# A change to a kernel

A Trainium2 kernel in raw Bass. Each change is traced through the code before it is run; then its result is given, and at the end why.

## The inputs

From the reference program:

~~~python
D_MODEL = 2048
BATCH = 1
SEQ = 1024
DEPTH = 1
MIX_WIDTH = D_MODEL
LRU_WIDTH = MIX_WIDTH // 2
LRU_BLOCKS = 8
LRU_BLOCK_DIM = LRU_WIDTH // LRU_BLOCKS
CONV_WIDTH = 4
LRU_C = 8.0
ATT_WIDTH = MIX_WIDTH - LRU_WIDTH
ATT_HEADS = 8
HEAD_DIM = ATT_WIDTH // ATT_HEADS
KV_LATENT = 256
IDX_HEADS = 16
IDX_DIM = 64
INDEX_TOPK = 256
Q_BLOCK = 128
REL_BUCKETS = 32
REL_MAX_DIST = 128
EPS = 1e-6
IN_SIZES = (
    LRU_WIDTH,
    LRU_WIDTH,
    ATT_HEADS * HEAD_DIM,
    KV_LATENT,
    ATT_WIDTH,
    IDX_HEADS * IDX_DIM,
    IDX_DIM,
    IDX_HEADS,
)
IN_COLS = sum(IN_SIZES)
IN_SPLITS = tuple(int(v) for v in np.cumsum(IN_SIZES)[:-1])
kernel_name = "hymba_rglru_dsa_hybrid"
_drawn_inputs = setup_inputs
def setup_inputs(seed: int = 0) -> dict:
    key = jax.random.key(seed)
    ks = jax.random.split(key, 20)
    f32 = jnp.float32
    nrm = lambda k, shape, scale: jax.random.normal(k, shape, f32) * scale
    a0 = jax.random.uniform(ks[9], (DEPTH, LRU_WIDTH), f32, 0.9, 0.999)
    s0 = a0 ** (1.0 / LRU_C)
    lam = jnp.log(s0) - jnp.log1p(-s0)
    return {
        "x": nrm(ks[0], (BATCH, SEQ, D_MODEL), 1.0),
        "norm_g": 1.0 + nrm(ks[1], (DEPTH, D_MODEL), 0.02),
        "w_in": nrm(ks[2], (DEPTH, D_MODEL, IN_COLS), D_MODEL ** -0.5),
        "conv_w": nrm(ks[3], (DEPTH, CONV_WIDTH, LRU_WIDTH), CONV_WIDTH ** -0.5),
        "conv_b": nrm(ks[4], (DEPTH, LRU_WIDTH), 0.01),
        "lru_wa": nrm(ks[5], (DEPTH, LRU_BLOCKS, LRU_BLOCK_DIM, LRU_BLOCK_DIM), LRU_BLOCK_DIM ** -0.5),
        "lru_ba": nrm(ks[6], (DEPTH, LRU_WIDTH), 0.01),
        "lru_wx": nrm(ks[7], (DEPTH, LRU_BLOCKS, LRU_BLOCK_DIM, LRU_BLOCK_DIM), LRU_BLOCK_DIM ** -0.5),
        "lru_bx": nrm(ks[8], (DEPTH, LRU_WIDTH), 0.01),
        "lru_lambda": lam,
        "ckv_norm_g": 1.0 + nrm(ks[10], (DEPTH, KV_LATENT), 0.02),
        "idx_k_norm_g": 1.0 + nrm(ks[11], (DEPTH, IDX_DIM), 0.02),
        "idx_k_norm_b": nrm(ks[12], (DEPTH, IDX_DIM), 0.01),
        "w_uk": nrm(ks[13], (DEPTH, ATT_HEADS, HEAD_DIM, KV_LATENT), HEAD_DIM ** -0.5),
        "w_uv": nrm(ks[14], (DEPTH, ATT_HEADS, KV_LATENT, HEAD_DIM), KV_LATENT ** -0.5),
        "w_out": nrm(ks[15], (DEPTH, MIX_WIDTH, D_MODEL), MIX_WIDTH ** -0.5),
        "rel_bias": nrm(ks[16], (REL_BUCKETS, ATT_HEADS), 0.5),
        "final_norm_g": 1.0 + nrm(ks[17], (D_MODEL,), 0.02),
    }
def setup_inputs(seed=0):
    import zlib
    import numpy as np
    out = dict(_drawn_inputs(seed))
    spreads = {}
    factors = {'norm_g': 4.841,
     'conv_b': 10.77,
     'lru_ba': 64.0,
     'lru_bx': 64.0,
     'ckv_norm_g': 8.0,
     'idx_k_norm_g': 8.0,
     'idx_k_norm_b': 8.0,
     'final_norm_g': 8.002}
    for name, (base, spread) in spreads.items():
        noise = np.random.default_rng([zlib.crc32(name.encode()), seed]).standard_normal(out[name].shape)
        drawn = base * np.exp(spread * noise) if base else spread * noise
        out[name] = __import__('jax').numpy.asarray(drawn.astype(out[name].dtype))
    for name, factor in factors.items():
        out[name] = (out[name] * factor).astype(out[name].dtype)
    return out
~~~

## The kernel

This version passes the check below. Parts that the changes do not touch are left out, as marked.

~~~python
import math
from contextlib import ExitStack
import concourse.bass as bass
from concourse import mybir
F32 = mybir.dt.float32
F32R = mybir.dt.float32r
BF16 = mybir.dt.bfloat16
ALU = mybir.AluOpType
ACT = mybir.ActivationFunctionType
AX = mybir.AxisListType
ds = bass.ds
P = 128
D = 2048
S = 1024
KT = D // P
QB = S // P
LRU = 1024
G = LRU // P
CONV = 4
NH = 8
HD = 128
C = 256
CT = C // P
IH = 16
ID = 64
# ... lines 26 to 30 left out
COL_XA, COL_GA, COL_Q, COL_CKV, COL_GB, COL_QI, COL_KI = 0, 1024, 2048, 3072, 3328, 4352, 5376
KW = ID + IH
PIECES = 4
PK = KT // PIECES
# ... lines 35 to 40 stand in the diff
FULL = sum((q + 1) * P for q in range(QB))
OFF = [P * q * (q + 1) // 2 for q in range(QB)]
# ... lines 43 to 46 left out
ROUNDS = TOPK // 8
BR = 3 * P
OC = 512
OCH = D // OC
OPK = 2
OP = KT // OPK
HALF_T = 4
def off(q):
    return OFF[q] - OFF[FIRST_SCORED]
class Tally:
    def __init__(self, sem):
        self.sem, self.base, self.n = sem, 0, 0
    def did(self, ins):
        ins.then_inc(self.sem, 1)
        self.n += 1
        return self.base + self.n
    def now(self):
        return self.base + self.n
    def enter(self, i, per):
        self.start, self.per = self.base + self.n, per
        self.base, self.n = self.start + i * per, 0
    def leave(self, count):
        assert self.n == self.per, (self.n, self.per)
        self.base, self.n = self.start + count * self.per, 0
def layer(nc, a, out):
# ... lines 72 to 75 left out
    c_d = nc.dram_tensor("c_dram", [CT, P, S], F32).ap()
    wk_d = nc.dram_tensor("wuk_dram", [NH, P, CT, HD], F32).ap()
# ... lines 78 to 80 left out
    with ctx:
        def sem(name):
            return ctx.enter_context(nc.semaphore(name))
        def alloc(stack):
            return lambda name, shape, dt=F32: stack.enter_context(nc.sbuf_tensor(name, shape, dt))
        sb = alloc(ctx)
        hT_hi = sb("hT_hi", [P, KT, S], F32R)
        hT_lo = sb("hT_lo", [P, KT, S], F32R)
        ident = sb("ident", [P, P])
# ... lines 90 to 92 left out
        lru_p = par_t[:, CONV * G:(CONV + 4) * G].rearrange("p (k g) -> p k g", g=G)
        c_g = par_t[:, PARS - 4:PARS - 2]
        k_gb = par_t[0:ID, PARS - 2:PARS]
        decay = sb("decay", [P, 2, G])
# ... lines 97 to 103 stand in the diff
        ph = ExitStack()
        sbp = alloc(ph)
        w_raw = sbp("w_raw", [P, PIECES, PK, P])
        w_hi = sbp("w_hi", [P, PIECES, PK, P], F32R)
# ... lines 108 to 119 stand in the diff
        p0.close()
        scores = sbp("scores", [P, SCORED])
        pb = ExitStack()
        sB = alloc(pb)
# ... lines 124 to 137 left out
        stack_a0 = sB("stack_a0", [P, S], F32R)
        stack_b0 = sB("stack_b0", [P, S], F32R)
        relu = [sB(f"relu{i}", [P, S]) for i in range(2)]
        stack_a, stack_b = [stack_a0, stack_a1], [stack_b0, stack_b1]
# ... lines 142 to 152 stand in the diff
        mask = sC("mask", [P, FULL], BF16)
        pc.close()
        ph.close()
        ph = ExitStack()
        s3 = alloc(ph)
# ... lines 158 to 167 stand in the diff
        tb = [s3(f"tb{i}", [P, 2 * P]) for i in range(2)]
        yf = s3("yf", [P, 2 * P])
        before = 4 * (CT * S + 6 * S + 21 * P + 14 * 2 * P + 4 * P + 4 * CT * HD + 4 * P + 2 * P)
        assert before == mask_at
        s3("mask_kept", [P, FULL], BF16)
        yl_raw = s3("yl_raw", [P, NT])
        pT = [pT0, pT1]
        ph.close()
        ph = ExitStack()
# ... lines 177 to 185 stand in the diff
        ph.close()
        PS = [ctx.enter_context(nc.psum_tensor(f"ps{i}", [P, S], F32)) for i in range(4)]
        PJ, X = PS[0:2], PS[2:4]
# ... lines 189 to 197 left out
        small_in = sem("small_in")
        small_tp = sem("small_tp")
        small_cp = sem("small_cp")
# ... lines 201 to 203 left out
        bias_st = sem("bias_st")
        wuk_in = sem("wuk_in")
        wuk_tp = sem("wuk_tp")
# ... lines 207 to 213 stand in the diff
        h_hi = sem("h_hi")
        h_lo = sem("h_lo")
        w_in_s = [sem(f"w_in{j}") for j in range(PIECES)]
        w_hi_s = sem("w_hi_s")
        w_lo_s = sem("w_lo_s")
        w_used = sem("w_used")
        pj_free = [sem("pj_free0"), sem("pj_free1")]
# ... lines 221 to 235 left out
        c_st = sem("c_st")
# ... lines 237 to 247 left out
        i_sig = sem("i_sig")
# ... lines 249 to 251 left out
        root = sem("root")
        y_lru = sem("y_lru_s")
        y_st = sem("y_st")
        d_sig = sem("d_sig")
        q_st = sem("q_st")
        gate_st = sem("gate_st")
        mask_s = sem("mask_s")
        c_ld = sem("c_ld")
# ... lines 260 to 266 left out
        ro_mm = sem("ro_mm")
# ... lines 268 to 274 left out
        p_cp = sem("p_cp")
# ... lines 276 to 281 left out
        res_in = sem("res_in")
# ... lines 283 to 288 left out
        out_st = sem("out_st")
        act_step = sem("act_step")
        dve_step = sem("dve_step")
        pool_step = sem("pool_step")
        def cols(t0, step=0, i=0):
# ... lines 294 to 299 left out
        def _(sp):
            def weights(t, c0, n=P):
# ... lines 302 to 312 stand in the diff
                               ("lru_lambda", G, P), ("ckv_norm_g", CT, P), ("idx_k_norm_g", 1, ID),
                               ("idx_k_norm_b", 1, ID)]:
                v = a[name][0]
# ... lines 316 to 327 stand in the diff
            weights(T_QI + 1, COL_QI + P)
            weights(T_QI + 2, COL_QI + 2 * P)
            sp.wait_ge(c_done, 4 * CT)
            for t in range(CT):
                sp.dma_start(c_d[t], c_sb[:, t, :]).then_inc(c_st, 16)
# ... lines 333 to 346 left out
            with sp.Fori(1, G) as g:
                lru_loads(g)
                sp.wait_ge(y_lru, g + 1)
                sp.dma_start(yl_d[ds(g - 1, 1)].rearrange("o p s -> (o p) s"), sg[:, :]).then_inc(y_st, 16)
                gate_loads(g)
            def att_loads(h):
                weights(T_ATT + 2 * h, COL_Q + h * P)
                weights(T_ATT + 1 + 2 * h, COL_GB + h * P)
            def att_stores(h):
                sp.wait_ge(pj_free[1], h + T_ATT // 2 + 2)
                sp.dma_start(q_d[ds(h, 1)].rearrange("o p s -> (o p) s"), av[:, :]).then_inc(q_st, 16)
                sp.wait_ge(pj_free[0], h + (T_ATT + 1) // 2 + 2)
                sp.dma_start(gate_d[ds(h, 1)].rearrange("o p s -> (o p) s"), rg[:, :]).then_inc(gate_st, 16)
# ... lines 360 to 377 stand in the diff
                             ).then_inc(kv_ld[p], 16)
            def qb_loads(h, p):
                sp.dma_start(qT[p][:, :], q_d[ds(h, 1)].rearrange("o p s -> (o p) s")).then_inc(qb_ld[p], 16)
                src = bias_d[ds(h, 1), P - 1:P - 1 + P * (BR - 1)].rearrange("o (p m) -> (o p) m", p=P)[:, 0:2 * P]
                sp.dma_start(tb[p][:, :], src).then_inc(qb_ld[p], 16)
# ... lines 383 to 387 left out
            def head_loads(h, p):
                sp.wait_ge(kv_mm_s, 4 * h - 4)
                kv_loads(h, p)
# ... lines 391 to 399 stand in the diff
                head_loads(i * 2 + 1, 1)
            v_out = w_out.rearrange("(j k p) e -> j p k e", j=OP, p=P)
# ... lines 402 to 406 left out
            sp.wait_ge(kv_mm_s, 4 * NH)
            out_weights(0, 0, range(2))
            sp.wait_ge(lg_used, 8 * (NH - 1))
            out_weights(0, 0, [2])
            tail_loads(NH - 1)
            sp.wait_ge(lg_used, 8 * NH)
            out_weights(0, 0, [3])
            sp.wait_ge(y_att, 4 * NH + 1)
# ... lines 415 to 426 stand in the diff
            out_weights(0, 0, range(4, OP))
            with sp.Fori(1, OCH) as c:
# ... lines 429 to 431 left out
            sp.wait_ge(out_st, 16 * HALF_T)
# ... lines 433 to 436 left out
            sp.wait_ge(out_st, 16 * 2 * HALF_T)
        @block.gpsimd
        def _(pool):
            nc.gpsimd.sem_inc(w_lo_s, PIECES)
            nc.gpsimd.sem_inc(wo_lo_s, 4)
            step = Tally(pool_step)
            nc.gpsimd.memset(ident[:, :], 0.0).then_inc(pool_step, 1)
            nc.gpsimd.memset(causal[:, :], 0.0).then_inc(pool_step, 1)
            pool.wait_ge(pool_step, 2)
            nc.gpsimd.affine_select(out=ident[:, :], in_=ident[:, :], compare_op=ALU.not_equal, fill=1.0,
# ... lines 447 to 458 stand in the diff
                    nc.gpsimd.tensor_tensor(w_lo[:, j, :, 0:n], w_raw[:, j, :, 0:n],
                                            w_hi[:, j, :, 0:n].bitcast(F32), ALU.subtract).then_inc(w_lo_s, 1)
            low(T_KW, KW)
# ... lines 462 to 468 stand in the diff
                    pool.dma_start(gate[:, r % 2, :], gate_d[ds(h, 1), :, 2 * r * P:2 * (r + 1) * P].rearrange(
                        "o p s -> (o p) s")).then_inc(gate_ld[r % 2], 16)
            pool.wait_ge(p_tp, 8 * NH + 3)
            with pool.Fori(0, 2 * OCH) as c:
                for j in range(OP):
                    pool.wait_ge(wo_hi_s, 8 * c + j + 1)
                    nc.gpsimd.tensor_tensor(wo_lo[:, j % 2, :, :], wo_raw[:, j % 4, :, :],
                                            wo_hi[:, j % 2, :, :].bitcast(F32), ALU.subtract).then_inc(wo_lo_s, 1)
        @block.scalar
        def _(act):
            nc.scalar.sem_inc(ix_relu, 2)
            nc.scalar.sem_inc(pj_free[0], 1)
            nc.scalar.sem_inc(pj_free[1], 1)
            nc.scalar.sem_inc(p_cp, 4)
            nc.scalar.sem_inc(o_sq, 1)
            nc.scalar.sem_inc(i_sig, 1)
            nc.scalar.sem_inc(y_st, 16)
            nc.scalar.sem_inc(q_st, 16)
# ... lines 487 to 529 stand in the diff
                    act.wait_ge(w_used, 4 * t + j + 1)
                    nc.scalar.activation(w_hi[:, j, :, 0:n], w_raw[:, j, :, 0:n], ACT.Copy).then_inc(w_hi_s, 1)
# ... lines 532 to 538 stand in the diff
            act.wait_ge(w_used, done(1))
            nc.scalar.activation(c_sb[:, 0, :], PJ[1][:, :], ACT.Copy).then_inc(pj_free[1], 1)
            act.wait_ge(pj_free[1], 2)
            nc.scalar.activation(c_sq[:, 0, :], c_sb[:, 0, :], ACT.Square).then_inc(c_sq_s, 1)
            act.wait_ge(k_dev, 1)
            nc.scalar.activation(k_t[:, :], kw_sb[0:ID, :], ACT.Square).then_inc(k_sq, 1)
            high(3)
            act.wait_ge(w_used, done(2))
            nc.scalar.activation(c_sb[:, 1, :], PJ[0][:, :], ACT.Copy).then_inc(pj_free[0], 1)
            act.wait_ge(pj_free[0], 3)
            nc.scalar.activation(c_sq[:, 1, :], c_sb[:, 1, :], ACT.Square).then_inc(c_sq_s, 1)
            act.wait_ge(k_var, 1)
            nc.scalar.activation(k_t[:, :], X[1][0:ID, :], ACT.Sqrt, bias=eps[0:ID, :]).then_inc(k_sd, 1)
            act.wait_ge(k_nrm, 1)
            nc.scalar.activation(k_t[:, :], kw_sb[0:ID, :], ACT.Identity, scale=k_gb[:, 0:1],
                                 bias=k_gb[:, 1:2]).then_inc(k_ln, 1)
            act.wait_ge(k_ln, 1)
            nc.scalar.activation(ki_hi[0:ID, :], k_t[:, :], ACT.Copy).then_inc(k_ln, 1)
            nc.scalar.activation(ki_hi[ID:P, :], k_t[:, :], ACT.Copy).then_inc(k_ln, 1)
# ... lines 558 to 561 left out
            nc.scalar.activation(c_rs[:, :], X[1][:, :], ACT.Sqrt, bias=eps[:, :]).then_inc(c_sd, 1)
            act.wait_ge(ki_done, 2)
            act.wait_ge(w_tp, 1)
            def stacks(t, par):
                act.wait_ge(w_used, done(t))
                act.wait_ge(ix_mm, t * UNITS - UNITS * (T_QI - 1))
                nc.scalar.activation(stack_a[par][0:ID, :], PJ[par][0:ID, :], ACT.Copy).then_inc(st_hi, 1)
                nc.scalar.activation(stack_b[par][ID:P, :], PJ[par][ID:P, :], ACT.Copy).then_inc(st_hi, 1)
# ... lines 570 to 591 left out
            with act.Fori(0, G) as g:
# ... lines 593 to 597 left out
                nc.scalar.activation(xc[:, :], PJ[1][:, :], ACT.Identity, scale=conv_w[:, CONV - 1, ds(g, 1)],
                                     bias=par(0)).then_inc(xc0, 1)
                high(g * 2 + (T_LRU + 2))
                act.wait_ge(gates_mm, g + 2)
                nc.scalar.activation(rg[:, :], X[0][:, :], ACT.Sigmoid, bias=par(1)).then_inc(r_sig, 1)
                nc.scalar.activation(ig[:, :], X[1][:, :], ACT.Sigmoid, bias=par(2)).then_inc(i_sig, 1)
                act.wait_ge(y_st, 16 * g + 16)
                nc.scalar.activation(sg[:, :], PJ[0][:, :], ACT.Sigmoid).then_inc(g_sig, 1)
# ... lines 606 to 608 left out
                act.wait_ge(act_step, s)
                nc.scalar.activation(rg[:, :], av[:, :], ACT.Square).then_inc(a_sq, 1)
                act.wait_ge(one_m, g + 1)
                nc.scalar.activation(th[:, :], th[:, :], ACT.Sqrt).then_inc(root, 1)
                step.leave(G)
            act.wait_ge(y_lru, G + 1)
            def att(h, last):
                high(h * 2 + (T_ATT + 1))
                act.wait_ge(w_used, h * 8 + done(T_ATT))
                act.wait_ge(q_st, h * 16 + 16)
                nc.scalar.activation(av[:, :], PJ[1][:, :], ACT.Copy, scale=-HD ** -0.5).then_inc(pj_free[1], 1)
                if not last:
                    high(h * 2 + (T_ATT + 2))
# ... lines 622 to 628 stand in the diff
                for k in range(2):
                    act.wait_ge(kv_mm_s, 4 * h + 2 * part + k + 1)
                    src = X[1][:, k * NT:(k + 1) * NT]
# ... lines 632 to 635 left out
                    nc.scalar.activation(dst, src, ACT.Copy).then_inc(kv_cp, 1)
            def softexp(h, q):
                act.wait_ge(lg_used, 8 * h + q + 1)
                nc.scalar.activation(prob[q], prob[q], ACT.Exp, scale=-1.0,
                                     bias=sums[:, q, 0:1], accum_out=sums[:, q, 1:2]).then_inc(p_exp, 1)
            def p_copy(h, q):
                act.wait_ge(p_tp, 8 * h + q + 4)
                if q % 2 == 0:
                    act.wait_ge(ro_mm, 4 * h + q // 2 + 3)
                nc.scalar.activation(pT[(q // 2) % 2][:, 0:q + 1, (q % 2) * P:(q % 2) * P + P],
                                     LG[q][:, 0:(q + 1) * P].rearrange("p (t s) -> p t s", s=P),
# ... lines 647 to 657 stand in the diff
                        kv(h + 1, 1 - p, 1)
                    if q in (4, 6):
                        k = q // 2 - 2
                        act.wait_ge(yl_ld, 32 * h + 16 * k + 16)
                        nc.scalar.activation(hT_hi[:, ds(h, 1), k * NT:(k + 1) * NT],
                                             yl_raw[:, :].rearrange("p (o s) -> p o s", o=1), ACT.Copy
                                             ).then_inc(yl_hi, 1)
            kv(0, 0, 0)
            kv(0, 0, 1)
            softexp(0, 0)
            softexp(0, 1)
            with act.Fori(0, 3) as i:
                act_head(i * 2, 0)
                act_head(i * 2 + 1, 1)
            act_head(6, 0)
            act_head(7, 1, last=True)
            def out_high(cg, js):
                for j in js:
                    act.wait_ge(wo_in[j % 4], 32 * cg + 16 * (j // 4) + 16)
                    act.wait_ge(wo_used, 8 * cg + j + 1)
                    nc.scalar.activation(wo_hi[:, j % 2, :, :], wo_raw[:, j % 4, :, :], ACT.Copy
                                         ).then_inc(wo_hi_s, 1)
            def squares(cg, c):
# ... lines 681 to 687 stand in the diff
                nc.scalar.activation(fstat[:, 1, :], fstat[:, 0, :], ACT.Sqrt, scale=1.0 / D, bias=eps[:, :]
                                     ).then_inc(f_sd, 1)
# ... lines 690 to 703 left out
        def _(pe):
# ... lines 705 to 707 left out
            nc.tensor.sem_inc(gates_mm, 1)
            nc.tensor.sem_inc(p_tp, 3)
# ... lines 710 to 737 stand in the diff
                    pe.wait_ge(w_lo_s, 4 * t + j + 1 + PIECES)
                    for k in range(PK):
                        kt = j * PK + k
                        for n in range(2):
                            o = PJ[par][0:m, n * NT:(n + 1) * NT]
                            hi, lo = hT_hi[:, kt, n * NT:(n + 1) * NT], hT_lo[:, kt, n * NT:(n + 1) * NT]
                            whi, wlo = w_hi[:, j, k, 0:m], w_lo[:, j, k, 0:m]
                            end = kt == KT - 1
                            nc.tensor.matmul(o, wlo, hi, start=(kt == 0), stop=False)
                            nc.tensor.matmul(o, whi, lo, start=False, stop=False)
                            last = nc.tensor.matmul(o, whi, hi, start=False, stop=end)
                        if k == PK - 1:
                            last.then_inc(w_used, 1)
                        if between:
# ... lines 752 to 757 stand in the diff
                last = nc.tensor.matmul(X[0][0:ID, n * NT:(n + 1) * NT], ones_k[:, :],
# ... lines 759 to 778 left out
            def score(t, par, turn, ms, first=False):
                for m in ms:
# ... lines 781 to 783 left out
                    if m == 0:
                        pe.wait_ge(pj_free[par], turn + 2)
# ... lines 786 to 807 left out
            with pe.Fori(0, G) as g:
                project_tile(g * 2 + T_LRU, 1, g + T_LRU // 2)
                project_tile(g * 2 + (T_LRU + 1), 0, g + (T_LRU + 1) // 2)
                pe.wait_ge(pj_free[1], g + T_LRU // 2 + 2)
                pe.wait_ge(gw_in, g * 32 + 32)
                pe.wait_ge(i_sig, g + 1)
                for k in range(2):
                    for n in range(2):
# ... lines 816 to 822 stand in the diff
                if part == 0:
# ... lines 824 to 872 left out
            def pe_head(h, p, turn_next, last=False):
                for q in range(QB):
# ... lines 875 to 880 left out
                        logits(h, q + AHEAD, p, None)
# ... lines 882 to 890 stand in the diff
                    last = nc.tensor.matmul(X[1][:, k * NT:(k + 1) * NT], wk[0][:, t, :],
# ... lines 892 to 897 stand in the diff
            with pe.Fori(0, 3) as i:
# ... lines 899 to 904 left out
            def out_chunk(cg, th, u):
                for j in range(OP):
                    pe.wait_ge(wo_lo_s, 8 * cg + j + 5)
                    for q in range(HALF_T):
                        if j == 0:
                            pe.wait_ge(o_add, 4 * cg + q + 1)
                        tok = slice((th * HALF_T + q) * P, (th * HALF_T + q + 1) * P)
# ... lines 912 to 921 left out
            pe.wait_ge(y_att, 4 * NH + 1)
            pe.wait_ge(yl_lo, 1 + 2 * G)
# ... lines 924 to 928 left out
        def _(dve):
            nc.vector.sem_inc(h_lo, 4)
# ... lines 931 to 936 left out
            step = Tally(dve_step)
            tt, stt = nc.vector.tensor_tensor, nc.vector.scalar_tensor_tensor
            def chain(ins):
                dve.wait_ge(dve_step, step.did(ins))
            def hold():
                nc.vector.memset(pause[:, :], 0.0)
# ... lines 943 to 973 stand in the diff
            dve.wait_ge(consts, 1)
            for q in range(FIRST_SCORED, QB):
                s = step.did(nc.vector.tensor_copy(scores[:, off(q) + q * P:off(q) + (q + 1) * P], causal[:, :]))
            dve.wait_ge(dve_step, s)
            dve.wait_ge(small_cp, 1)
# ... lines 979 to 981 left out
            tt(sp_t[:, 0, :], sp_t[:, 4, :], lam, ALU.min).then_inc(sp_in, 1)
            dve.wait_ge(k_mean, 1)
            tt(kw_sb[0:ID, :], kw_sb[0:ID, :], X[0][0:ID, :], ALU.subtract).then_inc(k_dev, 1)
            dve.wait_ge(k_sd, 1)
            chain(nc.vector.reciprocal(k_t[:, :], k_t[:, :]))
            tt(kw_sb[0:ID, :], kw_sb[0:ID, :], k_t[:, :], ALU.mult).then_inc(k_nrm, 1)
            dve.wait_ge(w_tp, 1)
            nc.vector.tensor_scalar(w_nat[:, :, :], X[0][:, 0:QB * IH].rearrange("p (q h) -> p q h", h=IH),
                                    IH ** -0.5 * ID ** -0.5, None, ALU.mult).then_inc(w_nat_s, 1)
            dve.wait_ge(k_ln, 3)
            tt(ki_lo[0:ID, :], k_t[:, :], ki_hi[0:ID, :].bitcast(F32), ALU.subtract).then_inc(ki_done, 1)
            tt(ki_lo[ID:P, :], k_t[:, :], ki_hi[0:ID, :].bitcast(F32), ALU.subtract).then_inc(ki_done, 1)
# ... lines 994 to 1011 left out
            def norm_latent(j):
                tok = slice(j * S // 4, (j + 1) * S // 4)
# ... lines 1014 to 1042 left out
            def top_rounds(n):
                for _ in range(n):
                    for q in range(FIRST_SCORED, QB):
                        found = step.did(nc.vector.max(top8[:, q, :], scores[:, off(q):off(q) + (q + 1) * P]))
                    dve.wait_ge(dve_step, found)
                    hold()
                    for q in range(FIRST_SCORED, QB):
                        left = scores[:, off(q):off(q) + (q + 1) * P]
                        marked = step.did(nc.vector.match_replace(left, top8[:, q, :], left, TAKEN))
                    dve.wait_ge(dve_step, marked)
                    hold()
            per = ROUNDS // (G + NH)
            with dve.Fori(0, G) as g:
# ... lines 1056 to 1058 left out
                for n in (1, 2, 3):
# ... lines 1060 to 1063 left out
                    else:
                        tap.then_inc(pj_free[1], 1)
                top_rounds(per)
                dve.wait_ge(a_sq, g + 1)
                stt(th[:, :], rg[:, :], 1.0, th[:, :], ALU.add, ALU.mult).then_inc(one_m, 1)
                dve.wait_ge(i_sig, g + 2)
                chain(tt(ig[:, :], ig[:, :], xc[:, :], ALU.mult))
                dve.wait_ge(g_sig, g + 1)
                tt(sg[:, :], PJ[0][:, :], sg[:, :], ALU.mult).then_inc(pj_free[0], 1)
                dve.wait_ge(root, g + 1)
                chain(nc.vector.memset(th[:, 0:1], 1.0))
                chain(tt(ig[:, :], ig[:, :], th[:, :], ALU.mult))
                chain(nc.vector.tensor_tensor_scan(rg[:, :], av[:, :], ig[:, :], 0.0, ALU.mult, ALU.add))
# ... lines 1077 to 1089 stand in the diff
            nc.vector.memset(mask[:, P:2 * P], 0.0)
            nc.vector.tensor_scalar(mask[:, 0:P], causal[:, :], NEG / 2, BIG, ALU.is_lt, ALU.mult)
# ... lines 1092 to 1097 stand in the diff
                if q == 0:
                    dve.wait_ge(qb_ld[p], turn * 32 + 32)
# ... lines 1100 to 1107 left out
            def normalise(h, q):
                dve.wait_ge(p_exp, 8 * h + q + 1)
                chain(nc.vector.reciprocal(sums[:, q, 2:3], sums[:, q, 1:2]))
                nc.vector.tensor_scalar(prob[q], prob[q], sums[:, q, 2:3], None, ALU.mult).then_inc(p_norm, 1)
            def gated(h, r):
# ... lines 1113 to 1115 left out
                tok = slice(2 * r * P, 2 * (r + 1) * P)
                tt(yf[:, :], X[1][:, (r % 2) * NT:(r % 2) * NT + 2 * P], gate[:, r % 2, :], ALU.mult).then_inc(o_used, 1)
# ... lines 1118 to 1122 left out
            def dve_head(h, p, turn, last=False):
                for q in range(QB):
# ... lines 1125 to 1134 left out
                    if q in (4, 6):
# ... lines 1136 to 1138 left out
                        tt(hT_lo[piece], yl_raw[:, :].rearrange("p (o s) -> p o s", o=1),
                           hT_hi[piece].bitcast(F32), ALU.subtract).then_inc(yl_lo, 1)
# ... lines 1141 to 1153 left out
            dve.wait_ge(y_att, 4 * NH + 1)
            def add_residual(cg, c, u):
                for q in range(HALF_T):
                    if q < HALF_T - 1:
# ... lines 1158 to 1164 stand in the diff
                dve.wait_ge(res_in, 64 * (th_ + 1))
                with dve.Fori(0, OCH // 2) as i:
                    for u in range(2):
                        add_residual(i * 2 + (OCH * th_ + u), i * 2 + u, u)
                dve.wait_ge(o_sq, HALF_T * OCH * (th_ + 1) + 1)
                nc.vector.reduce_sum(fstat[:, 0, :], ssq[:, :, :], AX.X).then_inc(f_tot, 1)
# ... lines 1171 to 1177 stand in the diff
    dist = np.maximum(2 * P - 1 - np.arange(BR), 0)
# ... lines 1179 to 1202 left out
~~~

## The check

Each version is built for the chip and then run in the instruction-level simulator with its race detector on. The run must end, and the outputs must be finite and agree with the reference within bounds. A version can fail by a data race, a semaphore race, a deadlock, NaN or inf, wrong values, a read of memory that it has not written, or a refusal by the build. The simulator fills memory that was never written with NaN and refuses most reads of bytes that still belong to an earlier tile. The race detector takes semaphore waits and drains, with what follows from them, as order. Queue order serves between TensorE's matmuls and transposes, except in the row-tile case below; on another engine it does not order a compute instruction's write after an earlier compute instruction's read, whatever the distance. It also counts as data races, when nothing orders them, two engines on one PSUM bank and 32-partition quadrant, reads included; two matmuls from different row tiles of one tiling mode into one bank and quadrant; and two Pool instructions in which different Q7 cores both read or both write the same 16 partitions, the cores being counted from each operand's start partition. A wait on an engine's compute instruction covers its earlier compute instructions. Most reads of SBUF or PSUM bytes last written under another tensor's name are refused, padding included.

## Change 1, to the kernel above

~~~diff
--- before.py
+++ after.py
@@ -35,6 +35,7 @@
 T_KW, T_C, T_QI, T_LRU, T_ATT = 0, 1, 3, 11, 27
 TILES = 43
 PARS = (CONV + 4) * G + CT + 2
+XB = 4
 AHEAD = 3
 FIRST_SCORED = TOPK // P
 UNITS = 2 * (QB - FIRST_SCORED)
@@ -97,7 +98,7 @@
         sp_t = sb("sp_t", [P, 5, G])
         eps = sb("eps", [P, 1])
         pause = sb("pause", [P, 1])
-        stat = sb("stat", [P, 8])
+        stat = sb("stat", [P, 12])
         w_nat = sb("w_nat", [P, QB, IH])
         top8 = sb("top8", [P, QB, 8])
         sums = sb("sums", [P, QB, 3])
@@ -108,12 +109,10 @@
         w_lo = sbp("w_lo", [P, PIECES, PK, P], F32R)
         p0 = ExitStack()
         s0 = alloc(p0)
-        xin = s0("xin", [P, 2, D])
+        xin = s0("xin", [P, XB, D])
         g_bc = s0("g_bc", [P, D])
-        junk = s0("junk", [P, 2, D], BF16)
+        junk = s0("junk", [P, D], BF16)
         par_rows = s0("par_rows", [PARS, P])
-        wuk = s0("wuk", [P, NH, C])
-        wuk_t = s0("wuk_tr", [P, NH * CT, HD])
         onehot = s0("onehot", [BUCKETS, BR])
         rel = s0("rel", [BUCKETS, NH])
         bias_sb = s0("bias_sb", [NH, BR])
@@ -142,11 +141,20 @@
         pb.close()
         pc = ExitStack()
         sC = alloc(pc)
-        xc = sC("xc", [P, S])
         rg = sC("rg", [P, S])
-        th = sC("th", [P, S])
         av = sC("av", [P, S])
         ig = sC("ig", [P, S])
+        pu = ExitStack()
+        sU = alloc(pu)
+        wuk = sU("wuk", [P, NH, C])
+        wuk_t0 = sU("wuk_t0", [P, NH * CT // 2, HD])
+        pu.close()
+        pu = ExitStack()
+        wuk_t1 = alloc(pu)("wuk_t1", [P, NH * CT // 2, HD])
+        pu.close()
+        wuk_t = [wuk_t0, wuk_t1]
+        xc = sC("xc", [P, S])
+        th = sC("th", [P, S])
         sg = sC("sg", [P, S])
         w_gates = sC("w_gates", [P, 2, P])
         mask_at = 4 * (3 * PIECES * PK * P + SCORED + 6 * S + 2 * P)
@@ -158,10 +166,12 @@
         c_t = s3("c_t", [P, CT, S])
         kT = [s3(f"kT{i}", [P, S]) for i in range(2)]
         vN = [s3(f"vN{i}", [P, QB, HD]) for i in range(2)]
-        qT = [s3(f"qT{i}", [P, S]) for i in range(2)]
         prob_sb = s3("prob_sb", [P, (8 + 7 + 6) * P])
         pT0 = s3("pT0", [P, 6, 2 * P])
         pT1 = s3("pT1", [P, 8, 2 * P])
+        qT1 = s3("qT1", [P, S])
+        qT0 = s3("qT0", [P, S])
+        qT = [qT0, qT1]
         gate = s3("gate", [P, 2, 2 * P])
         wk = [s3(f"wk{i}", [P, CT, HD]) for i in range(2)]
         wv = [s3(f"wv{i}", [P, CT, HD]) for i in range(2)]
@@ -177,9 +187,12 @@
         s4 = alloc(ph)
         wo_raw = s4("wo_raw", [P, 4, OPK, OC])
         gf_bc = s4("gf_bc", [P, D])
+        wo_lo = s4("wo_lo", [P, 2, OPK, OC], F32R)
+        res01 = s4("res01", [P, 2, D])
+        s4("wo_pad", [P, P])
         wo_hi = s4("wo_hi", [P, 2, OPK, OC], F32R)
-        wo_lo = s4("wo_lo", [P, 2, OPK, OC], F32R)
-        res = s4("res", [P, HALF_T, D])
+        res23 = s4("res23", [P, 2, D])
+        res = [res01[:, 0, :], res01[:, 1, :], res23[:, 0, :], res23[:, 1, :]]
         junk4 = s4("junk4", [P, OC], BF16)
         ssq = s4("ssq", [P, HALF_T, OCH])
         fstat = s4("fstat", [P, 3, HALF_T])
@@ -207,7 +220,8 @@
         wuk_cp = sem("wuk_cp")
         wuk_st = sem("wuk_st")
         g_in = sem("g_in")
-        x_in = [sem(f"x_in{i}") for i in range(2)]
+        x_in = [sem(f"x_in{i}") for i in range(XB)]
+        x_rest = [sem(f"x_rest{i}") for i in range(QB - XB)]
         x_sd = sem("x_sd")
         x_norm = sem("x_norm")
         x_tp = sem("x_tp")
@@ -302,11 +316,15 @@
                 for j, src in enumerate(w_rows(c0, n)):
                     sp.wait_ge(w_lo_s, 4 * t + j + 1)
                     sp.dma_start(w_raw[:, j, :, 0:n], src).then_inc(w_in_s[j], 16)
+            def x_load(i):
+                sp.dma_start(xin[:, i, :], x[i * P:(i + 1) * P, :]).then_inc(x_in[i], 16)
+            x_load(0)
+            sp.dma_start(g_bc[:, :], a["norm_g"].broadcast_to([P, D])).then_inc(g_in, 16)
+            x_load(1)
             sp.dma_start(rel[:, :], a["rel_bias"]).then_inc(bias_in, 16)
             sp.dma_start(onehot[:, :], a["onehot"]).then_inc(bias_in, 16)
-            sp.dma_start(wuk[:, :, :], a["w_uk"][0].rearrange("h d c -> d h c")).then_inc(wuk_in, 16)
-            sp.dma_start(g_bc[:, :], a["norm_g"].broadcast_to([P, D])).then_inc(g_in, 16)
-            weights(T_KW, COL_KI, KW)
+            for i in range(2, XB):
+                x_load(i)
             sp.wait_ge(rows_clear, 1)
             rows = 0
             for name, n, m in [("conv_w", CONV * G, P), ("conv_b", G, P), ("lru_ba", G, P), ("lru_bx", G, P),
@@ -316,12 +334,10 @@
                 src = v.rearrange("j (g p) -> (j g) p", p=P) if len(v.shape) == 2 else v.rearrange("(g p) -> g p", p=m)
                 sp.dma_start(par_rows[rows:rows + n, 0:m], src).then_inc(small_in, 16)
                 rows += n
+            weights(T_KW, COL_KI, KW)
             sp.wait_ge(bias_cp, 1)
             sp.dma_start(bias_d.rearrange("h (p m) -> h p m", p=P),
                          bias_sb[:, :].rearrange("h (o m) -> h o m", o=1).broadcast_to([NH, P, BR])).then_inc(bias_st, 16)
-            sp.wait_ge(wuk_cp, 2)
-            sp.dma_start(wk_d.rearrange("h c t d -> c h t d"),
-                         wuk_t[:, :, :].rearrange("c (h t) d -> c h t d", t=CT)).then_inc(wuk_st, 16)
             weights(T_C, COL_CKV)
             weights(T_C + 1, COL_CKV + P)
             weights(T_QI, COL_QI)
@@ -360,18 +376,16 @@
             att_loads(0)
             sp.wait_ge(y_lru, G + 1)
             sp.dma_start(yl_d[G - 1], sg[:, :]).then_inc(y_st, 16)
-            with sp.Fori(1, NH) as h:
+            sp.dma_start(wuk[:, :, :], a["w_uk"][0].rearrange("h d c -> d h c")).then_inc(wuk_in, 16)
+            att_loads(1)
+            att_stores(0)
+            for k in range(2):
+                sp.wait_ge(wuk_cp, k + 1)
+                sp.dma_start(wk_d[k * NH // 2:(k + 1) * NH // 2].rearrange("h c t d -> c h t d"),
+                             wuk_t[k][:, :, :].rearrange("c (h t) d -> c h t d", t=CT)).then_inc(wuk_st, 16)
+            with sp.Fori(2, NH) as h:
                 att_loads(h)
                 att_stores(h - 1)
-            att_stores(NH - 1)
-            sp.wait_ge(mask_s, 1)
-            sp.wait_ge(y_st, 16 * (G + 1))
-            sp.wait_ge(q_st, 16 * (NH + 1))
-            sp.wait_ge(gate_st, 16 * (NH + 1))
-            sp.wait_ge(c_st, 16 * CT)
-            sp.wait_ge(wuk_st, 16)
-            sp.wait_ge(bias_st, 16)
-            sp.dma_start(c_t[:, :, :], c_d.rearrange("t p s -> p t s")).then_inc(c_ld, 16)
             def kv_loads(h, p):
                 sp.dma_start(wk[p][:, :, :], wk_d[ds(h, 1)].rearrange("o p t d -> (o p) t d")).then_inc(kv_ld[p], 16)
                 sp.dma_start(wv[p][:, :, :], a["w_uv"][0, ds(h, 1)].rearrange("o (t p) d -> (o p) t d", p=P)
@@ -391,9 +405,20 @@
                 sp.wait_ge(lg_used, 8 * h - 8)
                 qb_loads(h, p)
                 tail_loads(h - 1)
-            for h in range(2):
-                kv_loads(h, h)
-                qb_loads(h, h)
+            sp.wait_ge(c_st, 16 * CT)
+            sp.wait_ge(w_lo_s, 4 * TILES + 4)
+            sp.dma_start(c_t[:, :, :], c_d.rearrange("t p s -> p t s")).then_inc(c_ld, 16)
+            sp.wait_ge(wuk_st, 32)
+            kv_loads(0, 0)
+            sp.wait_ge(bias_st, 16)
+            sp.wait_ge(q_st, 32)
+            qb_loads(0, 0)
+            kv_loads(1, 1)
+            att_stores(NH - 1)
+            sp.wait_ge(mask_s, 1)
+            sp.wait_ge(y_st, 16 * (G + 1))
+            sp.wait_ge(q_st, 16 * (NH + 1))
+            qb_loads(1, 1)
             tail_loads(0)
             with sp.Fori(1, NH // 2) as i:
                 head_loads(i * 2, 0)
@@ -415,12 +440,12 @@
             def residual(th):
                 for q in range(HALF_T):
                     r0 = (th * HALF_T + q) * P
-                    sp.dma_start(res[:, q, :], x[r0:r0 + P, :]).then_inc(res_in, 16)
+                    sp.dma_start(res[q], x[r0:r0 + P, :]).then_inc(res_in, 16)
             def stores(th):
                 for q in range(HALF_T):
                     r0 = (th * HALF_T + q) * P
                     sp.wait_ge(f_out, HALF_T * th + q + 1)
-                    sp.dma_start(out[0, r0:r0 + P, :], res[:, q, :]).then_inc(out_st, 16)
+                    sp.dma_start(out[0, r0:r0 + P, :], res[q]).then_inc(out_st, 16)
             residual(0)
             sp.dma_start(gf_bc[:, :], a["final_norm_g"].rearrange("(o d) -> o d", o=1).broadcast_to([P, D])
                          ).then_inc(gf_in, 16)
@@ -447,12 +472,9 @@
                                     base=0, pattern=[[-1, P]], channel_multiplier=1).then_inc(id_made, 1)
             nc.gpsimd.affine_select(out=causal[:, :], in_=causal[:, :], compare_op=ALU.is_ge, fill=NEG,
                                     base=0, pattern=[[-1, P]], channel_multiplier=1).then_inc(consts, 1)
-            for u in range(2):
-                pool.dma_start(xin[:, u, :], x[u * P:(u + 1) * P, :]).then_inc(x_in[u], 16)
-            with pool.Fori(0, QB // 2 - 1) as k:
-                for u in range(2):
-                    pool.wait_ge(x_tp, 4 * k + 2 * u + 2)
-                    pool.dma_start(xin[:, u, :], x[ds(k * 2 * P + (2 + u) * P, P), :]).then_inc(x_in[u], 16)
+            for i in range(QB - XB):
+                pool.wait_ge(x_tp, 2 * i + 2)
+                pool.dma_start(xin[:, i, :], x[(i + XB) * P:(i + XB + 1) * P, :]).then_inc(x_rest[i], 16)
             def low(t, n=P):
                 for j in range(PIECES):
                     pool.wait_ge(w_hi_s, 4 * t + j + 1)
@@ -462,7 +484,7 @@
             with pool.Fori(1, TILES) as t:
                 low(t)
             pool.wait_ge(gate_st, 16 * (NH + 1))
-            pool.wait_ge(mask_s, 1)
+            pool.wait_ge(wuk_st, 32)
             with pool.Fori(0, NH) as h:
                 for r in range(4):
                     pool.wait_ge(o_used, 4 * h + r + 3)
@@ -487,43 +509,34 @@
             nc.scalar.sem_inc(gate_st, 16)
             step = Tally(act_step)
             done = lambda t: 4 * t + 8
-            def square(k, u):
-                act.wait_ge(x_in[u], 16 * k + 16)
-                step.did(nc.scalar.activation(junk[:, u, :], xin[:, u, :], ACT.Square, accum_out=stat[:, u:u + 1]))
-            def root_x(k, u):
-                act.wait_ge(act_step, step.now())
-                nc.scalar.activation(stat[:, 2 + u:3 + u], stat[:, u:u + 1], ACT.Sqrt, scale=1.0 / D,
-                                     bias=eps[:, :]).then_inc(x_sd, 1)
-            def high_x(k, u):
+            def square(i):
+                act.wait_ge(x_in[i] if i < XB else x_rest[i - XB], 16)
+                step.did(nc.scalar.activation(junk[:, :], xin[:, i % XB, :], ACT.Square,
+                                              accum_out=stat[:, i % XB:i % XB + 1]))
+            def root_x(i):
+                act.wait_ge(act_step, i + 1)
+                nc.scalar.activation(stat[:, XB + i % XB:XB + i % XB + 1], stat[:, i % XB:i % XB + 1], ACT.Sqrt,
+                                     scale=1.0 / D, bias=eps[:, :]).then_inc(x_sd, 1)
+            def high_x(i):
                 for j in range(2):
-                    act.wait_ge(x_tp, 4 * k + 2 * u + j + 1)
+                    act.wait_ge(x_tp, 2 * i + j + 1)
                     nc.scalar.activation(
-                        hT_hi[:, 8 * j:8 * j + 8, ds(k * 2 * P + u * P, P)],
-                        PS[2 * u + j][:, :].rearrange("p (t s) -> p t s", s=P), ACT.Copy).then_inc(h_hi, 1)
+                        hT_hi[:, 8 * j:8 * j + 8, i * P:(i + 1) * P],
+                        PS[2 * (i % 2) + j][:, :].rearrange("p (t s) -> p t s", s=P), ACT.Copy).then_inc(h_hi, 1)
             act.wait_ge(eps_made, 1)
-            square(0, 0)
+            square(0)
+            root_x(0)
+            square(1)
             act.wait_ge(bias_mm, 1)
             nc.scalar.activation(bias_sb[:, :], X[0][0:NH, 0:BR], ACT.Copy).then_inc(bias_cp, 1)
-            for k in range(2):
-                act.wait_ge(wuk_tp, k + 1)
-                nc.scalar.activation(wuk_t[:, 8 * k:8 * k + 8, :],
-                                     PJ[k][:, :].rearrange("p (t d) -> p t d", d=HD), ACT.Copy).then_inc(wuk_cp, 1)
+            for i in range(QB):
+                if i + 1 < QB:
+                    root_x(i + 1)
+                if i + 2 < QB:
+                    square(i + 2)
+                high_x(i)
             act.wait_ge(small_tp, 1)
             nc.scalar.activation(par_t[:, :], X[1][:, 0:PARS], ACT.Copy).then_inc(small_cp, 1)
-            with act.Fori(0, QB // 2 - 1) as k:
-                step.enter(k, 2)
-                root_x(k, 0)
-                square(k, 1)
-                high_x(k, 0)
-                root_x(k, 1)
-                square(k + 1, 0)
-                high_x(k, 1)
-                step.leave(QB // 2 - 1)
-            root_x(QB // 2 - 1, 0)
-            square(QB // 2 - 1, 1)
-            high_x(QB // 2 - 1, 0)
-            root_x(QB // 2 - 1, 1)
-            high_x(QB // 2 - 1, 1)
             def high(t, js=range(PIECES), n=P):
                 for j in js:
                     act.wait_ge(w_in_s[j], 16 * t + 16)
@@ -532,7 +545,6 @@
             high(0, n=KW)
             high(1)
             act.wait_ge(bias_st, 16)
-            act.wait_ge(wuk_st, 16)
             act.wait_ge(w_used, done(0))
             nc.scalar.activation(kw_sb[:, :], PJ[0][0:KW, :], ACT.Copy).then_inc(pj_free[0], 1)
             high(2)
@@ -622,7 +634,14 @@
                 act.wait_ge(w_used, h * 8 + done(T_ATT + 1))
                 act.wait_ge(pj_free[0], h + (T_ATT + 1) // 2 + 1)
                 nc.scalar.activation(ig[:, :], PJ[0][:, :], ACT.Sigmoid).then_inc(d_sig, 1)
-            with act.Fori(0, NH - 1) as h:
+            att(0, False)
+            for k in range(2):
+                if k == 0:
+                    act.wait_ge(y_st, 16 * (G + 1))
+                act.wait_ge(wuk_tp, k + 1)
+                nc.scalar.activation(wuk_t[k][:, :, :], X[k][:, :].rearrange("p (t d) -> p t d", d=HD), ACT.Copy
+                                     ).then_inc(wuk_cp, 1)
+            with act.Fori(1, NH - 1) as h:
                 att(h, False)
             att(NH - 1, True)
             def kv(h, p, part):
@@ -647,11 +666,11 @@
                                      ACT.Copy).then_inc(p_cp, 1)
             def act_head(h, p, last=False):
                 for q in range(QB):
+                    p_copy(h, q)
                     if q + 2 < QB:
                         softexp(h, q + 2)
                     elif not last:
                         softexp(h + 1, q + 2 - QB)
-                    p_copy(h, q)
                     if q == 0 and not last:
                         kv(h + 1, 1 - p, 0)
                     if q == 1 and not last:
@@ -681,7 +700,7 @@
                 for q in range(HALF_T):
                     act.wait_ge(o_add, 4 * cg + q + 9)
                     act.wait_ge(o_sq, 4 * cg + q + 1)
-                    nc.scalar.activation(junk4[:, :], res[:, q, ds(c * OC, OC)], ACT.Square,
+                    nc.scalar.activation(junk4[:, :], res[q][:, ds(c * OC, OC)], ACT.Square,
                                          accum_out=ssq[:, q, ds(c, 1)]).then_inc(o_sq, 1)
             def root_mean(th):
                 act.wait_ge(f_tot, th + 1)
@@ -710,28 +729,20 @@
             nc.tensor.sem_inc(ro_mm, 4)
             pe.wait_ge(bias_in, 32)
             nc.tensor.matmul(X[0][0:NH, 0:BR], rel[:, :], onehot[:, :], start=True, stop=True).then_inc(bias_mm, 1)
-            pe.wait_ge(wuk_in, 16)
             pe.wait_ge(id_made, 1)
-            for k in range(2):
-                for n in range(8):
-                    h, t = (8 * k + n) // CT, n % CT
-                    last = nc.tensor.transpose(PJ[k][:, n * P:(n + 1) * P], wuk[:, h, t * P:(t + 1) * P], ident[:, :])
-                last.then_inc(wuk_tp, 1)
-            pe.wait_ge(wuk_cp, 2)
             pe.wait_ge(bias_cp, 1)
-            pe.wait_ge(small_in, 16 * 8)
-            nc.tensor.transpose(X[1][:, 0:PARS], par_rows[:, :], ident[0:PARS, 0:PARS]).then_inc(small_tp, 1)
-            pe.wait_ge(small_cp, 1)
-            with pe.Fori(0, QB // 2) as k:
-                for u in range(2):
-                    pe.wait_ge(x_norm, k * 2 + u + 1)
+            with pe.Fori(0, QB // XB) as k:
+                for u in range(XB):
+                    pe.wait_ge(x_norm, k * XB + u + 1)
                     for j in range(2):
-                        pe.wait_ge(h_lo, k * 4 + 2 * u + j + 1)
+                        pe.wait_ge(h_lo, k * (2 * XB) + 2 * u + j + 1)
                         for n in range(8):
-                            last = nc.tensor.transpose(PS[2 * u + j][:, n * P:(n + 1) * P],
+                            last = nc.tensor.transpose(PS[2 * (u % 2) + j][:, n * P:(n + 1) * P],
                                                        xin[:, u, (8 * j + n) * P:(8 * j + n + 1) * P], ident[:, :])
                         last.then_inc(x_tp, 1)
             pe.wait_ge(h_lo, 4 + 2 * QB)
+            pe.wait_ge(small_in, 16 * 8)
+            nc.tensor.transpose(X[1][:, 0:PARS], par_rows[:, :], ident[0:PARS, 0:PARS]).then_inc(small_tp, 1)
             def project_tile(t, par, turn, m=P, between=None):
                 pe.wait_ge(pj_free[par], turn + 1)
                 for j in range(PIECES):
@@ -752,6 +763,7 @@
                             between(kt)
             project_tile(0, 0, 0, m=KW)
             project_tile(1, 1, 0)
+            pe.wait_ge(small_cp, 1)
             pe.wait_ge(pj_free[0], 2)
             pe.wait_ge(ones_made, 1)
             for n in range(2):
@@ -816,7 +828,16 @@
                         last = nc.tensor.matmul(X[k][:, n * NT:(n + 1) * NT], w_gates[:, k, :],
                                                 xc[:, n * NT:(n + 1) * NT], start=True, stop=True)
                 last.then_inc(gates_mm, 1)
-            with pe.Fori(0, NH) as h:
+            project_tile(T_ATT, 1, T_ATT // 2)
+            project_tile(T_ATT + 1, 0, (T_ATT + 1) // 2)
+            pe.wait_ge(wuk_in, 16)
+            pe.wait_ge(i_sig, G + 1)
+            for k in range(2):
+                for n in range(8):
+                    h, t = (8 * k + n) // CT, n % CT
+                    last = nc.tensor.transpose(X[k][:, n * P:(n + 1) * P], wuk[:, h, t * P:(t + 1) * P], ident[:, :])
+                last.then_inc(wuk_tp, 1)
+            with pe.Fori(1, NH) as h:
                 project_tile(h * 2 + T_ATT, 1, h + T_ATT // 2)
                 project_tile(h * 2 + (T_ATT + 1), 0, h + (T_ATT + 1) // 2)
             def kv_mm(h, p, part, turn):
@@ -882,9 +903,8 @@
                     elif not last:
                         logits(h + 1, q + AHEAD - QB, 1 - p, turn_next)
                 read_out(h, 3, p, last)
-            pe.wait_ge(pj_free[0], (TILES - 1) // 2 + 2)
             pe.wait_ge(c_ld, 16)
-            pe.wait_ge(mask_s, 1)
+            pe.wait_ge(wuk_cp, 2)
             pe.wait_ge(kv_ld[0], 32)
             for k in range(2):
                 for t in range(CT):
@@ -892,6 +912,8 @@
                                             c_t[:, t, k * NT:(k + 1) * NT], start=(t == 0), stop=(t == CT - 1))
                 last.then_inc(kv_mm_s, 1)
             kv_mm(0, 0, 1, 0)
+            pe.wait_ge(pj_free[0], TILES // 2 + 2)
+            pe.wait_ge(pj_free[1], TILES // 2 + 1)
             logits(0, 0, 0, 0)
             logits(0, 1, 0, 0)
             logits(0, 2, 0, 0)
@@ -943,31 +965,25 @@
             nc.vector.memset(eps[:, :], EPS).then_inc(eps_made, 1)
             nc.vector.memset(par_rows[:, :], 0.0).then_inc(rows_clear, 1)
             dve.wait_ge(g_in, 16)
-            def norm_x(k, u):
-                dve.wait_ge(x_sd, k * 2 + u + 1)
-                chain(nc.vector.reciprocal(stat[:, 4 + u:5 + u], stat[:, 2 + u:3 + u]))
-                stt(xin[:, u, :], xin[:, u, :], stat[:, 4 + u:5 + u], g_bc[:, :], ALU.mult, ALU.mult
+            def norm_x(i):
+                dve.wait_ge(x_sd, i + 1)
+                root, inverse = (stat[:, k * XB + i % XB:k * XB + i % XB + 1] for k in (1, 2))
+                chain(nc.vector.reciprocal(inverse, root))
+                stt(xin[:, i % XB, :], xin[:, i % XB, :], inverse, g_bc[:, :], ALU.mult, ALU.mult
                     ).then_inc(x_norm, 1)
-            def low_x(k, u):
+            def low_x(i):
                 for j in range(2):
-                    dve.wait_ge(h_hi, k * 4 + 2 * u + j + 1)
-                    tok = ds(k * 2 * P + u * P, P)
-                    tt(hT_lo[:, 8 * j:8 * j + 8, tok], PS[2 * u + j][:, :].rearrange("p (t s) -> p t s", s=P),
-                       hT_hi[:, 8 * j:8 * j + 8, tok].bitcast(F32), ALU.subtract).then_inc(h_lo, 1)
-            norm_x(0, 0)
-            with dve.Fori(0, QB // 2 - 1) as k:
-                step.enter(k, 2)
-                norm_x(k, 1)
-                low_x(k, 0)
-                norm_x(k + 1, 0)
-                low_x(k, 1)
-                step.leave(QB // 2 - 1)
-            norm_x(QB // 2 - 1, 1)
-            low_x(QB // 2 - 1, 0)
-            low_x(QB // 2 - 1, 1)
+                    dve.wait_ge(h_hi, 2 * i + j + 1)
+                    part = (slice(None), slice(8 * j, 8 * j + 8), slice(i * P, (i + 1) * P))
+                    tt(hT_lo[part], PS[2 * (i % 2) + j][:, :].rearrange("p (t s) -> p t s", s=P),
+                       hT_hi[part].bitcast(F32), ALU.subtract).then_inc(h_lo, 1)
+            norm_x(0)
+            for i in range(QB):
+                if i + 1 < QB:
+                    norm_x(i + 1)
+                low_x(i)
             dve.wait_ge(x_tp, 2 * QB)
             dve.wait_ge(bias_st, 16)
-            dve.wait_ge(wuk_st, 16)
             chain(nc.vector.memset(ones_k[:, :], 1.0 / ID))
             nc.vector.memset(ones_c[:, :], 1.0 / C).then_inc(ones_made, 1)
             chain(nc.vector.memset(scores[:, :], 0.0))
@@ -1077,13 +1093,16 @@
                 tt(sg[:, :], sg[:, :], rg[:, :], ALU.mult).then_inc(y_lru, 1)
                 step.leave(G)
             dve.wait_ge(y_lru, G + 1)
-            with dve.Fori(0, NH) as h:
-                step.enter(h, 12 * per)
-                top_rounds(per)
+            def finish_gate(h):
                 dve.wait_ge(d_sig, h + 1)
                 dve.wait_ge(gate_st, h * 16 + 16)
                 tt(rg[:, :], PJ[0][:, :], ig[:, :], ALU.mult).then_inc(pj_free[0], 1)
-                step.leave(NH)
+            with dve.Fori(0, NH - 1) as h:
+                step.enter(h, 12 * per)
+                top_rounds(per)
+                finish_gate(h)
+                step.leave(NH - 1)
+            top_rounds(per)
             for q in range(FIRST_SCORED, QB):
                 nc.vector.tensor_scalar(mask[:, OFF[q]:OFF[q] + (q + 1) * P], scores[:, off(q):off(q) + (q + 1) * P],
                                         (NEG + TAKEN) / 2, BIG, ALU.is_gt, ALU.mult)
@@ -1092,6 +1111,7 @@
             nc.vector.tensor_scalar(mask[:, 2 * P:3 * P], causal[:, :], NEG / 2, BIG, ALU.is_lt, ALU.mult
                                     ).then_inc(mask_s, 1)
             dve.wait_ge(mask_s, 1)
+            finish_gate(NH - 1)
             def softmin(h, q, p, turn):
                 w = (q + 1) * P
                 n = min(w, 2 * P)
@@ -1158,7 +1178,7 @@
                         dve.wait_ge(o_mm, cg * (HALF_T - 1) + q + 1)
                     else:
                         dve.wait_ge(wo_used, cg * OP + OP + 2)
-                    r = res[:, q, ds(c * OC, OC)]
+                    r = res[q][:, ds(c * OC, OC)]
                     tt(r, PS[2 * u + q // 2][:, (q % 2) * NT:(q % 2) * NT + OC], r, ALU.add).then_inc(o_add, 1)
             dve.wait_ge(gf_in, 16)
             for th_ in range(2):
@@ -1171,7 +1191,7 @@
                 dve.wait_ge(f_sd, th_ + 1)
                 chain(nc.vector.reciprocal(fstat[:, 2, :], fstat[:, 1, :]))
                 for q in range(HALF_T):
-                    stt(res[:, q, :], res[:, q, :], fstat[:, 2, q:q + 1], gf_bc[:, :], ALU.mult, ALU.mult
+                    stt(res[q], res[q], fstat[:, 2, q:q + 1], gf_bc[:, :], ALU.mult, ALU.mult
                         ).then_inc(f_out, 1)
 def distance_buckets():
     import numpy as np
~~~

### Trace

**Step 1. The hunks.**
- `XB = 4`; `stat` becomes 12 columns wide; `xin` has four slots, `junk` one; `wuk`, `wuk_t` leave p0.
- pc region: `rg, av, ig`, then `wuk`, `wuk_t0`, `wuk_t1` aliased under `xc, th, sg`.
- s3: `qT` moves behind `pT1`, as `qT1`, `qT0`. s4: `wo_lo`, `res01`, pad, `wo_hi`, `res23`.
- `x_in` has 4 semaphores, `x_rest` 4.
- SP: x loads first; small loads before `weights(T_KW)`; wuk traffic after the LRU; attention prologue waits rearranged.
- Pool: x reloads unrolled; `mask_s` wait becomes `wuk_st` 32.
- ACT, DVE: x normalisation unrolled; wuk copies after `att(0)`; `p_copy` before `softexp`; `finish_gate(7)` after the mask.
- PE: x Fori over 2×4; small transpose later; wuk transposes into `X`; `pj_free` waits after the first kv matmuls.

**Step 2. x pipeline, slots.** Does a reload overwrite a live slot? Pool waits `x_tp >= 2*i+2` before loading tile i+4 into slot i. For i=0 that is tile 0's second half, whose transposes follow `x_norm`, which follows `x_sd` and `square`. All readers precede. The last, i=3, needs `x_tp` 8. It holds.

`junk` and `stat`: `square(1)` follows `root_x(0)`, which waits `act_step` 1; `square(i+2)` follows `root_x(i+1)`, waiting i+2. `square(4)` rewrites `stat[:,0]` only after `x_rest[0]`, which descends from `x_sd` 1. `reciprocal` of tile 4 writes column 8 after `x_sd` 5, behind the same chain. Eight `did` calls are made on each engine, the number the old loops gave, so later Tally bases are unchanged.

**Step 3. x pipeline, PSUM.** PE waits `h_lo >= 8k+2u+j+1` with 4 preset. Tile 2 (k=0,u=2,j=0) needs 5, so `low_x(0)` j=0 is done with PS[0]. Tile 7, j=1 needs 16, so 12 real: tile 5's second half. ACT reads before DVE through `h_hi`. `bias_mm` uses X[0]; PE waits `bias_cp`. ACT reaches that copy without any transposed tile. Nothing circular appears.

**Step 4. Small transpose.** It follows `h_lo` 20, so X[1] is free; `small_cp` is waited before X is next used. Is `par_rows` overwritten early? It sits at p0 byte 45056. DVE memsets `ones_k`, `ones_c` after `x_tp` 16 and `bias_st`, with no link to `small_tp`. Their addresses are in left-out lines, so nothing can be concluded. `scores` (16896 bytes) lies wholly under `xin`, which is settled by `x_tp` 16.

**Step 5. wuk aliasing.** Region bytes: w_raw 0, w_hi 8192, w_lo 16384, scores 24576, rg 41472, av 45568, ig 49664, xc 53760, th 57856, sg 61952, w_gates 66048, mask 67072. `wuk` (8192) covers xc and th; `wuk_t0` covers sg; `wuk_t1` covers xc.
The load follows `y_lru` G+1, which covers DVE's reads, and through `gates_mm` and `root` PE's and ACT's accesses. `wuk_t0` is written after `y_st` 144, the last sg store. `wuk_t1` is written after `wuk_tp` 2, when PE has read all of wuk. X is free at `i_sig` 9. Each tensor is written under its own name before it is read.

**Step 6. Deadlock around wuk.** SP issues wuk, then `att_loads(1)`: tile 29 needs low(28), tile 30 low(29); `high(28)` and `high(29)` are both inside `att(0)`, ahead of the ACT wuk copies. PE projects 27 and 28 first. `att_stores(0)` needs `finish_gate(0)`, on DVE. The `wuk_cp` waits then clear. There is no cycle.

**Step 7. Prologue loads against the old names.** s3 bytes: c_t 0, kT 8192, vN 16384, prob_sb 24576, pT0 35328, pT1 41472 to 49664, qT1 49664, qT0 53760, gate 57856, wk 59904, wv 61952, tb 64000, yf 66048; the sum meets `mask_at`.
- c_t over w_raw: `w_lo_s` 176 = 4+172, the last Pool read. Closed.
- wk, wv, tb, qT0 over wuk, wuk_t0, wuk_t1: `wuk_st` 32. Closed.
- q_d[0]: `q_st` 32; only one store is in flight since ACT waits `q_st` before rewriting av.
- qT1 over ig: `att_stores(7)` waits `pj_free[0]` 23, after DVE's last read of ig.
- gate over th/wuk: Pool's `wuk_st` 32.

**Step 8. pT1 over rg and av.** This is a remaining overlap. pT1's first 4096 bytes are rg. The last reader of rg is the DMA in `att_stores(NH - 1)`: `sp.dma_start(gate_d[...], rg[:, :]).then_inc(gate_st, 16)`. Its completion is `gate_st` 144.

The removed block held `sp.wait_ge(gate_st, 16 * (NH + 1))` before `c_ld`, so every attention instruction of PE, ACT and DVE followed it. Who waits for 144 now? Pool alone, before its gate loads. SP's new prologue waits `q_st` 144 but not `gate_st`. `finish_gate(7)` waits `gate_st` 128, head 6's store.

First pT1 write: `p_copy(0, 2)`, (2//2)%2 = 1, to `pT1[:, 0:3, 0:128]`, inside rg. It waits `p_tp` 6 and `ro_mm` 4, the latter preset by PE's `sem_inc(ro_mm, 4)`. `p_tp` leads back through normalise, exp, softmin, logits(0,·): `qb_ld[0]`, `pj_free` 23 and 22, `kv_ld[0]`, `c_ld`. `pj_free[0]` 23 is also what lets SP issue the rg store; it orders the store's start with DVE's write, not its end. The DMA page says data has landed only with the full completion count.

**Step 9. Could another path carry 144?** Pool's gate loads raise `gate_ld`, which `gated` would presumably consume; its wait is left out. That helps only if `gated(0,0)` stands before `normalise(0,2)` on DVE. The order in `dve_head` is left out. `gated(0,0)` needs `read_out(0,0)`, hence `p_copy(0,1)`; a pipeline with `AHEAD = 3` gives no printed reason to hold normalise for it. `qb_ld[1]` carries `q_st`, and protects av. The printed lines show no ordering.

**Step 10. Remaining places.** ACT's `p_copy(q)` before `softexp(q+2)`: p_tp(q) needs exp q, issued two earlier, so no printed cycle. s4: wo_lo (24576 to 32768) over prob_sb, with Pool behind `p_tp` 67; wo_hi (49664 to 57856) over qT1 and qT0, with ACT behind the last p_copy; the res halves load after `y_att` 33. `finish_gate(7)` reads PJ[0] before PE's `pj_free[0]` 23 wait. All sound.

**Step 11. Weighing.** The one open fault is the ACT write of pT1 at head 0, q=2, against the DMA read of rg for gate head 7, after the `gate_st` wait went from SP. An order-based detector should report it whatever the timing; a left-out DVE order is the only visible escape. The forecast is a data race.

Verdict before the run: it fails with a data race (chance of passing: 33 in 100).

### Result

The version failed with a data race.

~~~text
RaceCondition: Single-core race (core 0)
WRITE(pT1) without proper synchronization with prior op READ(rg) that updates gate_st to 144, but this WRITE only waited on gate_st >= 128. The prior op is SDMA packets on HWDGE queue of SP (qSPDynamicHW) engines 0,1,2,3,4,5,6,7,8,9,10,11,12,13,14,15 (#239 on engine 0).
Prior Instruction I-439 :  SP DMACopy wait:S[pj_free0]>=23 out=[dt.float32@gate_dram_set+917504:[[1024, 128], [1, 1024]]] in=[dt.float32@rg_set:[[1024, 128], [1, 1024]]] queue=qSPDynamicHW mode=Copy oob_is_err=True cce_op=AluOpType.bypass single_packet=False ant_dge_precooked=True  update:S[gate_st]+=16
Current Instruction I-1749 : ACT Activation wait:S[ro_mm]>=R[Activation_tmp_1746] out=[dt.float32@pT1_set:[[2048, 128], [256, 3], [1, 128]]] in=[dt.float32@ps1_set:[[1024, 128], [1, 384]], 0, 1, 0] func=ActivationFunctionType.Copy  update:S[p_cp]++1
~~~

## Trying a fix

Step 8 found it: I-1749 is `p_copy(0, 2)`, I-439 head 7's store of `rg`. ACT knew only `gate_st` 128 of 144. ACT must wait for 144 before `act_head`; `q_st` 144 is added there because av, also under `pT1`, likely relies on left-out `qb_ld[1]` waits.

~~~diff
--- before.py
+++ after.py
@@ -686,4 +686,6 @@
             softexp(0, 0)
             softexp(0, 1)
+            act.wait_ge(q_st, 16 * (NH + 1))
+            act.wait_ge(gate_st, 16 * (NH + 1))
             with act.Fori(0, 3) as i:
                 act_head(i * 2, 0)
~~~

ACT is the only printed writer of `pT1`, so both waits stand before its first write over `rg` and `av`. No cycle appears: SP issues both stores after `pj_free` 22 and 23, which PE needs before `logits(0, 0)`, already behind `softexp(0, 0)`. No space or count changes. The remaining risk is a later overlap, in head 1 onward or the output phase, that the first message hid; the printed chains seem closed. Chance of passing: 85 in 100.

The patched version passed the check.

The patched version passed, not run on a chip: ACT's `gate_st` wait closes the reported pair, a cure. "ACT must wait for 144 before `act_head`" is too strong: `p_copy(0, 0)` and `p_copy(0, 1)` write `pT0`, so a wait before `p_copy(0, 2)` would serve. Their overlap with head 7's stores is given up. The `q_st` line guesses at left-out `qb_ld[1]` waits; no run tested it alone, so its need is unproven.

## Why change 1 failed

The deciding rule is in the Trainium skill's page "DMA: Bandwidth & Descriptors": only the full completion increment shows that a DMA is finished. Before the change, SP waited for that count ahead of the `c_t` load, and PE's `c_ld` wait passed the order on to the attention work of PE, ACT and DVE.

On a chip nothing would stop ACT from overwriting `rg` during the read, leaving wrong head 7 gates in `gate_d`; whether timing ever allows it is not run.

The trace in hindsight. Step 8 decided it, and its value for `finish_gate(7)` is the message's lower count. Steps 2, 5 and 7 hold too. Recounted: `p_tp` 2+4 = 6, `ro_mm` 1+3 = 4, `gate_st` 16+8·16 = 144, `w_lo_s` 4+172 = 176, and the s3 sum 67072.

Step 9 rested on the left-out order of `dve_head`; the result settles that no path carried the full count. Its remark that `qb_ld[1]` "protects av" was not shown: the first write there is `p_copy(0, 6)`, and the lines tying it to `qb_ld[1]` are left out. In the patched version the `q_st` wait covers it whatever they hold. Steps 4 and 10 also leaned on left-out lines.

To carry over. When a prologue's block of semaphore waits is split up, list each removed wait with the buffer whose DMA it closed, then find the first write by each engine or DMA to the bytes that now alias that buffer (and the first read as well, where the closed DMA wrote the buffer). A semaphore that lets the DMA start does not show that its read has ended.
